# A change to a kernel

A Trainium2 kernel in raw Bass. Each change is traced through the code before it is run; then its result is given, and at the end why.

## The inputs

From the reference program:

~~~python
D_MODEL = 1024
BATCH = 1
SEQ = 256
DEPTH = 2
N_EVEN = (DEPTH + 1) // 2
N_ODD = DEPTH // 2
N_Q_HEADS = 8
N_KV_HEADS = 2
HEAD_DIM = 64
Q_GROUP = N_Q_HEADS // N_KV_HEADS
WINDOW = 128
ATTN_BLOCK = 128
ALIBI_MAX = 8.0
CONV_WIDTH_B = D_MODEL // 2
CONV_GROUPS_B = 8
CONV_K_B = 3
Q_DIM = N_Q_HEADS * HEAD_DIM
KV_DIM = N_KV_HEADS * HEAD_DIM
EVEN_IN = Q_DIM + 2 * KV_DIM + 3 * CONV_WIDTH_B
EVEN_MIX = Q_DIM + CONV_WIDTH_B
EVEN_SPLITS = (Q_DIM, Q_DIM + KV_DIM, Q_DIM + 2 * KV_DIM, Q_DIM + 2 * KV_DIM + CONV_WIDTH_B, Q_DIM + 2 * KV_DIM + 2 * CONV_WIDTH_B)
LRU_WIDTH = D_MODEL
LRU_HEADS = 8
LRU_HEAD_DIM = LRU_WIDTH // LRU_HEADS
CONV_K_C = 4
LRU_C = 8.0
D_FF = (D_MODEL * 7) // 2
N_EXPERTS = 8
TOP_K = 2
MOE_BLOCK = 128
NORM_EPS = 1e-6
NEG_INF = -1e30
ROPE_THETA = 10000.0
Q_BLOCK = 128
BIG = 1e9
NSA_HEADS = 8
NSA_KV_GROUPS = 2
NSA_HEADS_PER_GROUP = NSA_HEADS // NSA_KV_GROUPS
CMP_BLOCK = 32
CMP_STRIDE = 16
CMP_HIDDEN = 256
SLC_BLOCK = 64
SLC_TOPK = 16
def setup_inputs(seed=0):
    out = dict(first_inputs(seed))
    for name, value in second_inputs(seed + 1).items():
        if name != "x":
            out[name + "_2"] = value
    return out
def setup_inputs(seed=0):
    import zlib
    import numpy as np
    out = dict(_drawn_inputs(seed))
    spreads = {}
    factors = {'hy_q_gain': 6.118,
     'hy_k_gain': 2.854,
     'rg_gate_a_b': 50.456,
     'rg_gate_x_b': 28.748,
     'cmp_pos_k_2': 32.298,
     'cmp_pos_v_2': 3.238,
     'diff_lk1_2': 5.555,
     'diff_lk2_2': 8.0,
     'sgu_norm_2': 7.964,
     'b_merge_2': 8.0,
     'hy_sinks': 8.0,
     'diff_subln_2': 2.954}
    for name, (base, spread) in spreads.items():
        noise = np.random.default_rng([zlib.crc32(name.encode()), seed]).standard_normal(out[name].shape)
        drawn = base * np.exp(spread * noise) if base else spread * noise
        out[name] = __import__('jax').numpy.asarray(drawn.astype(out[name].dtype))
    for name, factor in factors.items():
        out[name] = (out[name] * factor).astype(out[name].dtype)
    return out
~~~

## The kernel

This version passes the check below. Parts that the changes do not touch are left out, as marked.

~~~python
import math
from contextlib import ExitStack
import numpy as np
import concourse.bass as bass
from concourse import mybir
F32 = mybir.dt.float32
I32 = mybir.dt.int32
U32 = mybir.dt.uint32
ACT = mybir.ActivationFunctionType
ALU = mybir.AluOpType
AX = mybir.AxisListType
P = 128
D = 1024
KT = D // P
T = 256
# ... lines 16 to 19 left out
SLOTS = 6
# ... lines 21 to 24 left out
CAP = 84
# ... lines 26 to 76 left out
def fused_two_blocks(nc, ins, out):
# ... lines 78 to 80 left out
    with ExitStack() as ctx:
# ... lines 82 to 84 left out
        def sem(name):
            if name not in sems:
                sems[name] = ctx.enter_context(nc.semaphore(name))
            return sems[name]
        X = sb("x_res", [P, TT_, D])
        hT = sb("h_feat", [P, KT, T])
        ring = sb("weight_ring", [P, SLOTS, SLOTW])
        PJ = sb("proj", [P, 7680])
        ST = sb("stage", [P, 5120])
        TT = sb("heads_feat", [P, 6144])
        SG = sb("merge_gates", [P, 6144])
        GT = sb("gelu_tmp", [P, 2048])
        SC = sb("scores", [P, 2, 4, T])
# ... lines 98 to 108 left out
        router_w = sb("router_w", [P, KT, NEXP])
        gates = sb("moe_gates", [P, TT_, NEXP])
        wga = sb("nsa_gate_w", [P, KT, 24])
        GA = sb("nsa_gates", [P, TT_, 24])
        posr = sb("cmp_pos_rows", [32, 2, P])
        posT = sb("cmp_pos_cols", [P, 2, 32])
        cmp_sum = sb("cmp_sum", [P, 64])
        w2k = sb("cmp_w2k", [P, 2, 2, HD])
        w2v = sb("cmp_w2v", [P, 2, HD])
        hid = sb("cmp_hidden", [P, 2, 2, 2 * NCMP])
        hidv = sb("cmp_hidden_rep", [P, 2, 2, 4, 32])
# ... lines 120 to 125 stand in the diff
            SG[:, i * SLOTW:(i + 1) * SLOTW] for i in range(3)] + [PJ[:, 1536 + i * SLOTW:1536 + (i + 1) * SLOTW] for i in range(3)]
        GM = TT[:, 0:NEXP * T]
        hcur = TT[:, 2048:2048 + KT * CAP].rearrange("p (k c) -> p k c", k=KT)
        gcur = TT[:, 3072:3072 + T]
        ycur = TT[:, 4096:4096 + D]
        yfeat = TT[:, 5120:5120 + KT * CAP].rearrange("p (d c) -> p d c", d=KT)
        rank = small[:, 360:376].rearrange("p (t e) -> p t e", t=TT_)
        picked = small[:, 376:392].rearrange("p (t e) -> p t e", t=TT_)
        count8 = small[:, 392:400]
        iotac = PJ[:, 1408:1408 + CAP]
        tri = TT[:, 3328:3328 + P]
# ... lines 137 to 142 left out
        HB = SC[:, 0, :, :].rearrange("p (a f) t -> p a f t", a=2)
# ... lines 144 to 146 left out
        TH = GT[:, 0:1024].rearrange("p (a n) -> p a n", a=2)
        THS = GT[:, 0:4 * CAP]
        AAS = GT[:, 1024:1024 + 4 * CAP]
        AA = GT[:, 1024:2048].rearrange("p (a n) -> p a n", a=2)
# ... lines 151 to 155 left out
        SGv = SG[:, :].rearrange("p (n t) -> p n t", t=T)
        PJ2 = PJ[:, :].rearrange("p (t c) -> p t c", t=TT_)
# ... lines 158 to 160 left out
        QKV = PJ[:, 0:1536].rearrange("p (t c) -> p t c", t=TT_)
        HYC = PJ[:, 1536:1536 + 3072].rearrange("p (n t) -> p n t", t=T)
        HYX = PJ[:, 4608:4608 + 4 * 258].rearrange("p (n t) -> p n t", t=258)
        BM = SG[:, 0:2048].rearrange("p (h s) -> p h s", h=8)
        RY = PJ[:, 0:2048].rearrange("p (n t) -> p n t", t=T)
        RX = PJ[:, 2048:2048 + 8 * 259].rearrange("p (n t) -> p n t", t=259)
        RC = PJ[:, 4608:4608 + 2048].rearrange("p (n t) -> p n t", t=T)
# ... lines 168 to 229 left out
        norm_powers = [i for i, n in enumerate(POWER_ORDER) if n == "norm"]
# ... lines 231 to 252 left out
        def w_slot(q):
            return ring[:, q % SLOTS, :]
# ... lines 255 to 264 left out
        def _(sp):
            def load(q, src, shape=None, ecount=None):
                if ecount is not None or q >= SLOTS:
                    sp.wait_ge(sem("slots_used"), q - SLOTS + 1 + (0 if ecount is None else ecount))
# ... lines 269 to 271 left out
                sp.dma_start(dst, src).then_inc(sem(f"slot_in{q % SLOTS}"), 16)
# ... lines 273 to 282 left out
            def experts(wg, wu, wd):
# ... lines 284 to 288 left out
                def step(e, s, x, held_step=False):
                    for j in range(2):
                        load(q0 + j, columns_of(wg, e, s, j), 4, x)
                    for j in range(2):
                        if not (held_step and 2 + j == HELD_SLOT):
                            load(q0 + 2 + j, columns_of(wu, e, s, j), 4, x)
                    for j in range(2):
                        load(q0 + 4 + j, rows_of(e, s, j), 2, x)
# ... lines 297 to 307 left out
            def ffn(name, wg, wu, wd, steps):
                q0 = SLOT[name]
                def expert(e):
                    ec = 0
                    def step(s, b, x):
                        load(b, up(wg, e, s), KT, x)
                        load(b + 1, up(wu, e, s), KT, x)
                        load(b + 2, down(wd, e, s - 1, steps), 2, x)
# ... lines 316 to 324 left out
            def overflow(wg, wu, wd, steps):
                def put(q, src, k, extra, wait):
                    if wait:
                        sp.wait_ge(sem("slots_used_over"), q - SLOTS + 1 + extra)
                    sp.dma_start(w_slot(q).rearrange("p (k n) -> p k n", k=k), src).then_inc(
                        sem(f"slot_in_over{q % SLOTS}"), 16)
                sp.wait_ge(sem("slots_used"), SLOT["in0"])
                with sp.Fori(0, NEXP) as e:
# ... lines 333 to 336 left out
                    def step(s, b, x):
                        put(b, up(wg, e, s), KT, x, b >= SLOTS)
                        put(b + 1, up(wu, e, s), KT, x, b + 1 >= SLOTS)
                        put(b + 2, down(wd, e, s - 1, steps), 2, x, b + 2 >= SLOTS)
# ... lines 341 to 355 left out
            sp.wait_ge(sem("slots_used"), SLOT["ffn0"] + 1)
# ... lines 357 to 390 left out
        def _(pool):
# ... lines 392 to 424 left out
            def held_to_ring():
                q = SLOT["moe"] + HELD_STEP * SLOTS + HELD_SLOT
                for e in range(NEXP):
                    pool.wait_ge(sem(f"held_in{e}"), 16)
                    pool.wait_ge(sem("slots_used"), q + e * MOE_SLOTS - SLOTS + 1)
                    pool.tensor_copy(w_slot(q), held[e]).then_inc(sem(f"slot_in{q % SLOTS}"), 16)
# ... lines 431 to 487 left out
        def _(pe):
            n_act, n_dve, n_slot = [0], [0], [0]
            def act_job(emit, slot_job=False):
# ... lines 491 to 493 left out
                emit(ps[:, n % 2, :]).then_inc(sem("slots_used" if slot_job else "act_full"), 1)
                n_act[0] += 1
            def dve_job(emit, slot_job=False):
                n = n_dve[0]
                if n >= 2:
                    pe.wait_ge(sem("dve_drained"), n - 1)
                emit(ps[:, 2 + n % 2, :]).then_inc(sem("slots_used" if slot_job else "dve_full"), 1)
                n_dve[0] += 1
            def slot():
                q = n_slot[0]
                pe.wait_ge(sem(f"slot_in{q % SLOTS}"), 16 * (q // SLOTS + 1))
                n_slot[0] += 1
                return w_slot(q)
# ... lines 507 to 514 left out
            def paired(out_, lhs, rhs, start, stop):
                for c in (0, 64):
                    mm = pe.matmul(out_[c:c + 64], lhs[:, c:c + 64], rhs, start=start, stop=stop)
                return mm
            def token_major(lhs, w, n=COLS, kt=KT):
                def emit(bank):
                    for t in range(TT_):
                        for k in range(kt):
                            mm = (paired if n < P else pe.matmul)(bank[:, t * n:(t + 1) * n], lhs(k, t), w[:, k, :],
# ... lines 524 to 534 left out
            def h_tok(k, t):
                return hT[:, k, t * P:(t + 1) * P]
            def h_all(k):
                return hT[:, k, :]
# ... lines 539 to 548 left out
            def h_of(i):
                def part(k, t, first):
                    if first and k % 4 == 0:
                        pe.wait_ge(sem("dve_drained"), JOB[f"norm{i}"] + 2 * t + k // 4 + 1)
# ... lines 553 to 565 left out
            def start_stage(i, half):
                h, n = h_of(i), n_act[0]
                banks = [ps[:, (n + j) % 2, :] for j in range(2)]
# ... lines 569 to 576 left out
                half(h, w[0], banks[0], 1, True).then_inc(sem("slots_used"), 1)
                half(h, w[1], banks[1], 1, False).then_inc(sem("slots_used"), 1)
                n_act[0] += 2
            def out_stage(lhs, by_feature=False):
                ws = []
                def out_cols(t, c):
                    return ps[:, 4 + 2 * t + c // 2, (c % 2) * COLS:(c % 2 + 1) * COLS]
                if by_feature:
                    ws = [slot().rearrange("p (k n) -> p k n", k=KT) for c in range(4)]
                    for k in range(KT):
                        for c in range(4):
                            mm = pe.matmul(out_cols(0, c), lhs(k, 0, c == 0), ws[c][:, k, :],
                                           start=(k == 0 and c % 2 == 0), stop=(k == KT - 1), skip_group_check=True)
                    mm.then_inc(sem("y_first_full"), 1)
                for t in range(1 if by_feature else 0, TT_):
                    for c in range(4):
                        if t == 0:
                            ws.append(slot().rearrange("p (k n) -> p k n", k=KT))
                        for k in range(KT):
                            mm = pe.matmul(out_cols(t, c), lhs(k, t, c == 0), ws[c][:, k, :],
                                           start=(k == 0), stop=(k == KT - 1))
                        if t == 1:
# ... lines 599 to 605 stand in the diff
            def gate_up(q, s, rounds, wait, rhs=hT, n=T, over=""):
                for b in range(2):
                    w = landed(q + b, rounds, over).rearrange("p (k n) -> p k n", k=KT)
                    if b == 0 and wait is not None:
                        pe.wait_ge(sem("hidden_ready" + over), wait)
                    bank = ps[:, 2 * (s % 2) + b, :]
                    for m in range(2):
                        for k in range(KT):
# ... lines 614 to 619 stand in the diff
                for f in range(2):
                    for t in range(TT_):
                        for h in range(2):
                            mm = pe.matmul(ps[:, 4 + 2 * t + h, :], HB[:, s % 2, f, t * P:(t + 1) * P],
                                           w[:, f, h * 512:(h + 1) * 512],
                                           start=(start and f == 0), stop=(stop and f == 1))
                mm.then_inc(sem("slots_used" + over), 1)
            def down_last(q, s):
                qs = (q, q + 1)
                w = []
                for t in range(TT_):
                    for j in range(2):
                        if t == 0:
                            w.append(landed(qs[j], 0).rearrange("p (f n) -> p f n", f=2))
                            pe.wait_ge(sem("hidden_ready"), steps_done[0] + s + j + 1)
                        for f in range(2):
                            for h in range(2):
                                mm = pe.matmul(ps[:, 4 + 2 * t + h, :], HB[:, (s + j) % 2, f, t * P:(t + 1) * P],
                                               w[j][:, f, h * 512:(h + 1) * 512], start=False, stop=(j == 1 and f == 1))
                        if t == 1:
                            mm.then_inc(sem("slots_used"), 1)
                        elif j == 1:
                            mm.then_inc(sem("y_first_full"), 1)
            def ffn(name, steps, after):
                q0 = SLOT[name]
                assert q0 == n_slot[0]
                a0, y0 = steps_done[0], experts_done[0]
                pe.wait_ge(sem("act_drained"), n_act[0])
                h = h_of(after)
                norm(after, 0)
                w = [landed(q0, 0).rearrange("p (k n) -> p k n", k=KT)]
                feature_half(h, w[0], ps[:, 0, :], 0, True)
                norm(after, 1)
                w.append(landed(q0 + 1, 0).rearrange("p (k n) -> p k n", k=KT))
                feature_half(h, w[1], ps[:, 1, :], 0, False)
                for b in range(2):
                    feature_half(h, w[b], ps[:, b, :], 1, b == 0).then_inc(sem("slots_used"), 1)
                gate_up(q0 + 2, 1, 0, a0 if a0 else None)
# ... lines 658 to 675 stand in the diff
                assert q0 == n_slot[0]
                pe.wait_ge(sem("act_drained"), n_act[0])
                pe.wait_ge(sem("dve_drained"), n_dve[0])
                def columns_by_tokens(b, banks, n, e):
                    for j in range(2):
                        w = landed(q0 + b + j, n).rearrange("p (k n) -> p k n", k=4)
                        if j == 0 and len(banks) == 1:
                            pe.wait_ge(sem("gate_sums_read"), n + 1)
                        elif len(banks) == 1:
                            pe.wait_ge(sem("tokens_ready"), e * 2 + 2)
# ... lines 686 to 688 left out
                        for m in range(4):
                            out_ = ps[:, banks[m // each], m % each * CAP:(m % each + 1) * CAP]
                            for k in range(4):
                                for c in (0, 64):
                                    mm = pe.matmul(out_[c:c + 64], w[:, k, m * P + c:m * P + c + 64],
                                                   hcur[:, 4 * j + k, :], start=(j == 0 and m % each == 0 and k == 0),
                                                   stop=(j == 1 and k == 3), skip_group_check=True)
                            if len(banks) == 2 and j == 1 and m == 1:
                                mm.then_inc(sem("up_half_full"), 1)
                        mm.then_inc(sem("slots_used"), 1)
                def down_wide(b, n):
                    for j in range(2):
                        w = landed(q0 + b + j, n).rearrange("p (f n) -> p f n", f=2)
                        pe.wait_ge(sem("expert_hidden"), n * 2 + 2 + j)
                        for f in range(2):
                            for d in range(KT):
                                for c in (0, 64):
                                    mm = pe.matmul(ps[c:c + 64, 4 + d // 4, (d % 4) * CAP:(d % 4 + 1) * CAP],
                                                   w[:, f, d * P + c:d * P + c + 64], HBS[:, 2 * j + f, :],
                                                   start=False, stop=(j == 1 and f == 1), skip_group_check=True)
                        mm.then_inc(sem("slots_used"), 1)
                def gather(e):
                    pe.wait_ge(sem("selection_ready"), e + 1)
                    for k in range(KT):
                        for t in range(TT_):
                            for c in (0, 64):
                                mm = pe.matmul(ps[c:c + 64, k // 4, k % 4 * CAP:(k % 4 + 1) * CAP],
                                               XN[:, t, k * P + c:k * P + c + 64], selcur[:, t, :],
                                               start=(k % 4 == 0 and t == 0), stop=(t == 1), skip_group_check=True)
                        if k % 4 == 3:
                            mm.then_inc(sem("gathered"), 1)
                def gate_matrices():
                    pe.wait_ge(sem("selection_gates_ready"), 1)
                    for e in range(NEXP):
                        b = (2, 3, 6, 7)[e // 2]
                        for t in range(TT_):
                            mm = pe.transpose(ps[0:CAP, b, (e % 2) * T + t * P:(e % 2) * T + (t + 1) * P], SELG[:, t, e, :],
# ... lines 726 to 728 left out
                def step(n, e):
                    columns_by_tokens(0, (0,), n, e)
                    columns_by_tokens(2, (1, 2), n, e)
                    down_wide(4, n)
                def turn(e):
                    pe.wait_ge(sem("expert_out_copied"), e + 1)
                    pe.wait_ge(sem("scatter_added"), e * 2 + 2)
                    for d in range(KT):
                        mm = pe.transpose(ps[0:CAP, 6 + d // 4, (d % 4) * P:(d % 4 + 1) * P], yfeat[:, d, :], ident[:, :])
                    mm.then_inc(sem("expert_out_turned"), 1)
                def scatter(t, e):
# ... lines 740 to 743 left out
                    for h in range(2):
                        mm = pe.matmul(ps[:, (6, 2)[t] + h, :], gcur[0:CAP, t * P:(t + 1) * P],
# ... lines 746 to 750 left out
                with pe.Fori(0, STEPS_M) as i:
                    step(i, 0)
                gate_matrices()
                with pe.Fori(0, NEXP - 1) as e:
# ... lines 755 to 761 left out
                    with pe.Fori(0, STEPS_M) as i:
                        step(e * STEPS_M + i + STEPS_M, e + 1)
# ... lines 764 to 769 left out
                experts_done[0] += 1
            def overflow(steps):
                o = "_over"
                with pe.Fori(0, NEXP) as e:
                    es, ea = e * (3 * steps // SLOTS), e * steps
                    pe.wait_ge(sem("ffn_out_over"), e + 1)
                    gate_up(0, 0, es, None, over=o)
                    gate_up(2, 1, es, None, over=o)
                    down(4, 0, es, ea + 1, True, False, o)
                    with pe.Fori(0, (steps - 2) // 2) as i:
                        for j in range(2):
                            s = 2 + j
                            x = ea + i * 2
                            gate_up(3 * s - 1, s, es + i, s - 1 + x, over=o)
                            down(3 * s + 1, s - 1, es + i, s + x, False, False, o)
                    down(3 * steps - 1, steps - 1, es, steps + ea, False, True, o)
            def ffn_drained():
                pe.wait_ge(sem("hidden_ready"), steps_done[0])
# ... lines 788 to 855 left out
            pe.wait_ge(sem("dve_drained"), JOB["hy_pv_end"])
# ... lines 857 to 889 left out
            pe.wait_ge(sem("dve_drained"), JOB["norm3"] + 2)
            router(0)
            norm(3, 1, 1)
            pe.wait_ge(sem("dve_drained"), JOB["norm3_end"])
# ... lines 894 to 896 left out
            def ranks(bank):
                pe.matmul(bank[:, 0:16], tri, picked.rearrange("p t e -> p (t e)"), start=True, stop=False,
                          skip_group_check=True)
# ... lines 900 to 910 left out
            for l in range(L2):
# ... lines 912 to 938 left out
                def emit(bank):
                    for k in range(8):
                        for j in range(4):
# ... lines 942 to 944 left out
                            if k == 7 and j < 3:
                                mm.then_inc(sem("slots_used"), 1)
# ... lines 947 to 1026 left out
                def meanwhile(i):
                    fill(FILL["units"][i + 1])
                    if i == TURN_AT:
                        pe.wait_ge(sem("nsa_ready"), 4 * (l + 1))
                        pe.wait_ge(sem("dve_drained"), sgu_done)
# ... lines 1032 to 1035 left out
                for n, i in enumerate(BRANCH_ORDER):
# ... lines 1037 to 1053 left out
        def _(act):
            n_job = [0]
            n_full = [0]
            def drain(move, q=None):
                n = n_job[0]
# ... lines 1059 to 1061 left out
                else:
                    act.wait_ge(sem("slots_used"), q + 1)
                move(ps[:, n % 2, :]).then_inc(sem("act_drained"), 1)
                n_job[0] += 1
            def copy(out_, in_):
                return act.activation(out_, in_, ACT.Copy)
            norms = [0]
            def sum_squares(t):
                act.activation(GT[:, 0:D], X[:, t, :], ACT.Square, accum_out=ssq[:, t:t + 1]).then_inc(
                    sem("sum_squares"), 1)
                act.wait_ge(sem("sum_squares"), 2 * norms[0] + t + 1)
            def norm(first_sem, first, second_sem, second):
                act.wait_ge(sem(first_sem), first)
                sum_squares(0)
                act.wait_ge(sem("rstd_ready"), norm_powers[2 * norms[0]] + 1)
                act.activation(XN[:, 0, :], X[:, 0, :], ACT.Copy, scale=rstd[:, 0:1]).then_inc(sem("xn_ready"), 1)
# ... lines 1078 to 1084 stand in the diff
                    act.wait_ge(sem("gate_ready" + over), ready)
                act.activation(TH[:, s % 2, :], ps[:, 2 * (s % 2), 0:n], ACT.Tanh, scale=0.5).then_inc(
                    sem("tanh_ready" + over), 1)
            def ffn(name, steps):
# ... lines 1089 to 1101 stand in the diff
                    act.memzero(ps[:, 4:6, 0:4 * CAP]).then_inc(sem("expert_sums_clear"), 1)
                def steps(e):
                    with act.Fori(0, STEPS_M) as i:
                        n = e * STEPS_M + i
                        act.wait_ge(sem("slots_used"), q0 + 2 + n * 6)
                        act.wait_ge(sem("gate_sums_read"), n + 1)
                        act.activation(THS, ps[:, 0, 0:4 * CAP], ACT.Tanh, scale=0.5).then_inc(sem("gate_tanh"), 1)
                def sums_out(e):
                    act.wait_ge(sem("slots_used"), q0 + MOE_SLOTS + e * MOE_SLOTS)
                    act.activation(yfeat, ps[:, 4:6, 0:4 * CAP].rearrange("p a (d c) -> p a d c", d=4),
                                   ACT.Copy).then_inc(sem("expert_out_copied"), 1)
                def rows_out(e):
                    act.wait_ge(sem("expert_out_turned"), e + 1)
                    act.activation(ycur[0:CAP, :], ps[0:CAP, 6:8, :].rearrange("p a b -> p (a b)"),
# ... lines 1116 to 1119 left out
                for j in range(2):
                    act.wait_ge(sem("gate_matrices_full"), j + 1)
                    act.activation(GM[0:CAP, 4 * j * T:4 * (j + 1) * T],
                                   ps[0:CAP, (2, 6)[j]:(4, 8)[j], :].rearrange("p a b -> p (a b)"), ACT.Copy).then_inc(
                        sem("gate_matrices_copied"), 1)
                with act.Fori(0, NEXP - 1) as e:
# ... lines 1126 to 1132 left out
            def overflow(steps):
                o = "_over"
                with act.Fori(0, NEXP) as e:
                    es, ea = e * (3 * steps), e * steps
                    act.wait_ge(sem("ffn_out_over"), e + 1)
                    step(0, 0 + es, None, over=o)
                    step(1, 2 + es, None, over=o)
                    with act.Fori(0, (steps - 2) // 2) as i:
                        for j in range(2):
                            s = 2 + j
                            step(s, 3 * s - 1 + es + i * 6, s - 1 + ea + i * 2, over=o)
            units = [0]
            def attention(kinds, sinks=False, between=None):
# ... lines 1146 to 1161 left out
                for i, (kd, t, g) in enumerate(todo):
                    u = u0 + i
                    for j in range(t + 1):
                        if u >= 2 and j == 0:
                            act.wait_ge(sem("dve_full"), pv_full[u - 2])
                        drain(lambda bank: copy(PT[:, u % 2, j * 512:(j + 1) * 512], bank))
# ... lines 1168 to 1174 left out
            drain(lambda bank: copy(COL[:, 0:na], bank[:, 0:na]))
            def hy_in(i):
                c = HY_ORDER[i]
                if i < 3:
                    drain(lambda bank: copy(QKV[:, :, c * COLS:(c + 1) * COLS],
                                            bank.rearrange("p (t n) -> p t n", t=2)), SLOT["hy_in"] + i)
                else:
                    drain(lambda bank: copy(HYC[:, 2 * (c - 3):2 * (c - 3) + 2, :],
# ... lines 1183 to 1185 left out
            drain(lambda bank: copy(COL[:, P:P + nb], bank[:, 0:nb]))
            act.wait_ge(sem("act_drained"), JOB["params_b_end"])
            act.activation(HCOL[:, 0:na], COL[:, 0:na], ACT.Copy, scale=0.5).then_inc(sem("half_cols"), 1)
            act.activation(HCOL[:, P:P + nb], COL[:, P:P + nb], ACT.Copy, scale=0.5).then_inc(sem("half_cols"), 1)
            act.wait_ge(sem("half_cols"), 2)
            for j in range(3):
                drain(lambda bank: copy(TTv[:, 2 * j:2 * j + 2, :], bank.rearrange("p (m n) -> p m n", m=2)))
            attention(1, True, lambda i: hy_in({-1: 7, 2: 8}[i]) if i in (-1, 2) else None)
            for j in range(2):
                drain(lambda bank: copy(TTv[:, 8 + 2 * j:10 + 2 * j, :], bank.rearrange("p (m n) -> p m n", m=2)))
# ... lines 1196 to 1200 left out
            def x_part(c):
                drain(lambda bank: copy(RX[:, 2 * c:2 * c + 2, 3:259], bank.rearrange("p (m n) -> p m n", m=2)),
                      SLOT["rg_x"] + c)
            def y_part(c):
                def move(bank):
                    copy(PJ[:, 512 * c:512 * c + 512], bank)
                    return act.activation(RG[:, 512 * c:512 * c + 512], bank, ACT.Square, scale=math.sqrt(0.044715))
                drain(move, SLOT["rg_y"] + c)
            def y_tanh(c):
                act.wait_ge(sem("rg_gelu_in"), c + 1)
                g = RG[:, 512 * c:512 * c + 512]
                act.activation(g, g, ACT.Tanh, scale=GELU_C).then_inc(sem("rg_gelu_tanh"), 1)
            TR = SG[:, 0:2048].rearrange("p (h t) -> p h t", h=8)
            TI = SG[:, 2048:4096].rearrange("p (h t) -> p h t", h=8)
            TA = SG[:, 4096:6144].rearrange("p (h t) -> p h t", h=8)
            def gate_part(h):
                def gates_of(bank):
                    act.activation(TR[:, h, :], bank[:, 0:T], ACT.Tanh, scale=0.5, bias=half("rg_gate_a_b", h))
# ... lines 1219 to 1222 left out
                act.wait_ge(sem("act_drained"), n_job[0])
# ... lines 1224 to 1249 left out
            for l in range(L2):
# ... lines 1251 to 1265 left out
                def inputs(c, q):
                    drain(lambda bank: copy(PJ2[:, :, c * COLS:(c + 1) * COLS],
# ... lines 1268 to 1273 left out
                def fill(count):
                    for _ in range(count):
                        c = filled[0] - N_Z
                        def move(bank):
                            for m in range(2):
                                x = act.activation(SGv[:, 2 * c + m, :], bank[:, m * T:(m + 1) * T], ACT.Tanh,
                                                   scale=0.5, bias=half("b_merge_2", 24 * l + 2 * c + m))
                            return x
                        if c < 0:
                            def z_part(bank, i=filled[0]):
                                z = bank.rearrange("p (t n) -> p t n", t=2)
                                copy(PJ2[:, :, 2816 + COLS * i:2816 + COLS * (i + 1)], z)
                                return act.activation(GZ[:, :, COLS * i:COLS * (i + 1)], z, ACT.Square,
                                                      scale=math.sqrt(0.044715))
# ... lines 1288 to 1291 left out
                drain(lambda bank: copy(posT[:, :, :], bank[:, 0:64].rearrange("p (i j) -> p i j", i=2)))
                for j in range(12):
                    drain(lambda bank: copy(TTv[:, 2 * j:2 * j + 2, :], bank.rearrange("p (m n) -> p m n", m=2)))
# ... lines 1295 to 1298 left out
                drain(lambda bank: copy(CR, bank[:, 0:COLS]), SLOT[f"cmp{l}"] + 3)
                def hidden(bank):
                    v = bank[:, 0:2 * 64].rearrange("p (m i g n) -> p m i g n", m=2, i=2, g=2)
                    for i in range(2):
                        x = copy(hid[:, i, :, :].rearrange("p m (g n) -> p m g n", g=2), v[:, :, i, :, 0:NCMP])
# ... lines 1304 to 1306 left out
                act.activation(GT[:, 256:376], GT[:, 256:376], ACT.Tanh, scale=GELU_C).then_inc(sem("cmp_gelu_tanh"), 1)
                fill(FILL["gelu"])
                drain(lambda bank: copy(SWT[:, :, :], bank.rearrange("p (g s) -> p g s", g=4)))
                drain(lambda bank: copy(kcT[:, :], bank[:, 0:30]))
                def diag(bank):
                    for g in range(2):
                        for h in range(4):
                            x = copy(VB[32 * h:32 * h + 32, g, h, :], bank[32 * h:32 * h + 32, g * HD:(g + 1) * HD])
# ... lines 1315 to 1319 left out
                act.activation(GZ, GZ, ACT.Tanh, scale=GELU_C).then_inc(sem("sgu_gelu_tanh"), 1)
                fill(FILL["softmax"])
                for i in range(4):
                    drain(lambda bank: copy(PT[:, 0, i * P:(i + 1) * P], bank[:, 0:P]))
# ... lines 1324 to 1328 left out
                def turned(j):
                    drain(lambda bank: copy(TTv[:, 2 * j:2 * j + 2, :], bank.rearrange("p (m n) -> p m n", m=2)))
# ... lines 1331 to 1340 left out
                if l == L2 - 1:
                    act.dma_start(SG[:, 0:D], ins["final_norm_2"].partition_broadcast(P)).then_inc(sem("final_gain_in"), 16)
# ... lines 1343 to 1348 left out
        def _(dve):
            n_job = [0]
            links = [0]
            def link(ins_):
                links[0] += 1
                ins_.then_inc(sem("dve_linked"), 1)
                dve.wait_ge(sem("dve_linked"), links[0])
            n_full = [0]
            def drain(move, q=None, extra=None):
                n = n_job[0]
# ... lines 1359 to 1361 left out
                else:
                    dve.wait_ge(sem("slots_used"), q + 1)
                if extra is not None:
                    extra(ps[:, 2 + n % 2, :])
                move(ps[:, 2 + n % 2, :]).then_inc(sem("dve_drained"), 1)
                n_job[0] += 1
            norms, powers = [0], [0]
            def tt(o, a, b, op):
                return dve.tensor_tensor(o, a, b, op)
            def stt(o, a, s, b, op0, op1):
                return dve.scalar_tensor_tensor(out=o, in0=a, scalar=s, in1=b, op0=op0, op1=op1)
            def power(out_, sums, n, name, eps=EPS):
                dve.tensor_scalar(out_, sums, 1.0 / n, eps, ALU.mult, ALU.add).then_inc(sem("ms_ready"), 1)
# ... lines 1375 to 1377 left out
                dve.wait_ge(sem("sum_squares"), 2 * norms[0] + t + 1)
# ... lines 1379 to 1381 left out
            def norm(gain, second=None, between=None):
                def turned(t):
                    for j in range(2):
                        g = COL[:, gain + 4 * j:gain + 4 * j + 4].unsqueeze(2).to_broadcast([P, 4, P])
                        drain(lambda bank: tt(hT[:, 4 * j:4 * j + 4, t * P:(t + 1) * P],
# ... lines 1387 to 1400 left out
            firsts, outs = [0], [0]
            def y_half(t, scale):
                return stt(X[:, t, :], ps[:, 4 + 2 * t:6 + 2 * t, :].rearrange("p a b -> p (a b)"), scale, X[:, t, :],
                           ALU.mult, ALU.add)
            def first_half(scale):
                firsts[0] += 1
                dve.wait_ge(sem("y_first_full"), firsts[0])
                y_half(0, scale).then_inc(sem("x_first_ready"), 1)
            def out_stage(scale, name, gain, between=None):
                first_half(scale)
                def second():
# ... lines 1412 to 1418 stand in the diff
                stt(AA[:, p, :], TH[:, p, :], 1.0, ps[:, 2 * p, 0:n], ALU.add, ALU.mult).then_inc(
                    sem("gate_ready" + over), 1)
                dve.wait_ge(sem("gate_ready" + over), done + 1)
                dve.wait_ge(sem("slots_used" + over), q + 2)
                h = HB[:, p, :, :].rearrange("p f t -> p (f t)")
                tt(h, AA[:, p, :], ps[:, 2 * p + 1, 0:n], ALU.mult).then_inc(sem("hidden_ready" + over), 1)
            def flush(gate, name, done):
                for t in range(TT_):
                    r = y_half(t, gate(t))
                r.then_inc(sem(name), 1)
# ... lines 1429 to 1443 stand in the diff
                    dve.wait_ge(sem("slots_used"), q0 + 3 * steps)
                    y_half(1, 0.5).then_inc(sem("ffn_out"), 1)
                return second
            def moe(meanwhile):
                q0 = SLOT["moe"]
                for name in ("scatter_added", "gate_sums_read", "expert_hidden"):
                    dve.engine_nop().then_inc(sem(name), 1)
                hidden = HBS.rearrange("p f c -> p (f c)")
                def added(t, e):
                    dve.wait_ge(sem("scatter_full"), e * 2 + t + 1)
                    y = ps[:, (6, 2)[t]:(8, 4)[t], :].rearrange("p a b -> p (a b)")
# ... lines 1455 to 1460 left out
                def tokens(e):
                    g0 = at["norm_ffn"] + 8
                    for b in range(2):
                        dve.wait_ge(sem("gathered"), e * 2 + b + 1)
                        tt(hcur[:, 4 * b:4 * b + 4, :], ps[:, b, 0:4 * CAP].rearrange("p (k c) -> p k c", k=4),
                               COL[:, g0 + 4 * b:g0 + 4 * b + 4].unsqueeze(2).to_broadcast([P, 4, CAP]),
                           ALU.mult).then_inc(sem("tokens_ready"), 1)
                def steps(e):
                    with dve.Fori(0, STEPS_M) as i:
# ... lines 1470 to 1472 left out
                        stt(AAS, THS, 1.0, ps[:, 0, 0:4 * CAP], ALU.add, ALU.mult).then_inc(sem("gate_sums_read"), 1)
                        dve.wait_ge(sem("gate_sums_read"), n + 2)
                        dve.wait_ge(sem("up_half_full"), n + 1)
                        tt(hidden[:, 0:2 * CAP], AAS[:, 0:2 * CAP], ps[:, 1, 0:2 * CAP], ALU.mult).then_inc(
                            sem("expert_hidden"), 1)
                        dve.wait_ge(sem("slots_used"), q0 + 4 + n * 6)
                        tt(hidden[:, 2 * CAP:4 * CAP], AAS[:, 2 * CAP:4 * CAP], ps[:, 2, 0:2 * CAP],
# ... lines 1480 to 1495 left out
                with dve.Fori(0, NEXP - 1) as e:
# ... lines 1497 to 1502 left out
                outs_done[0] += 1
                added(1, NEXP).then_inc(sem("ffn_out"), 1)
                dve.wait_ge(sem("ffn_out"), outs_done[0])
                dve.wait_ge(sem("scatter_added"), 2 * NEXP + 2)
            def overflow(steps):
# ... lines 1508 to 1512 left out
                with dve.Fori(0, NEXP) as e:
                    es, ea = e * (3 * steps), e * steps
                    step(0, 0 + es, 0 + ea, over=o)
                    step(1, 2 + es, 1 + ea, over=o)
                    with dve.Fori(0, (steps - 2) // 2) as i:
                        for j in range(2):
                            s = 2 + j
                            step(s, 3 * s - 1 + es + i * 6, s + ea + i * 2, over=o)
# ... lines 1521 to 1523 left out
            def attention(kinds, mask_of, finish, sinks=False):
                u0 = units[0]
                todo = [(kd, t, g) for kd in range(kinds) for t in range(TT_) for g in range(2)]
                def masked(i):
# ... lines 1528 to 1535 left out
                    stt(s, ps[:, 4 + 2 * b:6 + 2 * b, :].rearrange("p a (c n) -> p (a c) n", c=2)[:, :, 0:nk],
# ... lines 1537 to 1539 left out
                    if sinks:
# ... lines 1541 to 1543 left out
                        link(tt(sks[:, b, :].rearrange("p (r c) -> p r c", r=2), sk, mv, ALU.subtract))
# ... lines 1545 to 1547 left out
                for i, (kd, t, g) in enumerate(todo):
# ... lines 1549 to 1660 left out
            def gelu_of(i):
                y, g = PJ[:, i * 512:(i + 1) * 512], RG[:, i * 512:(i + 1) * 512]
                dve.wait_ge(sem("act_drained"), JOB["rg_mix"] + RG_ORDER.index(f"y{i}") + 1)
                stt(g, g, 1.0, y, ALU.add, ALU.mult).then_inc(sem("rg_gelu_in"), 1)
# ... lines 1665 to 1704 left out
            def top_two(t):
                drain(lambda bank: dve.tensor_copy(lg[:, t, :], bank[:, 0:NEXP]))
                dve.wait_ge(sem("dve_drained"), n_job[0])
# ... lines 1708 to 1717 left out
            tt(e2, top8[:, :, 1], top8[:, :, 0], ALU.subtract).then_inc(sem("moe_gate_arg"), 1)
            def gate_weights():
# ... lines 1720 to 1729 left out
                dve.wait_ge(sem("dve_drained"), n_job[0])
                dve.tensor_scalar(over_i[:, :], over_f, float(CAP), None, ALU.is_gt).then_inc(sem("overflow_known"), 1)
            drain(lambda bank: dve.tensor_copy(small[:, 360:376], bank[:, 0:16]))
            dve.wait_ge(sem("dve_drained"), n_job[0])
# ... lines 1734 to 1746 left out
            for l in range(L2):
# ... lines 1748 to 1826 left out
                dve.wait_ge(sem("dve_drained"), n_job[0])
                link(dve.tensor_reduce(cmx, pc, AX.X, ALU.max))
                tt(pc, pc, cmx.unsqueeze(3).to_broadcast([P, 2, 8, NCMP]), ALU.subtract).then_inc(sem("cmp_shifted"), 1)
                z = PJ2[:, :, 2816:3840]
                dve.wait_ge(sem("act_drained"), JOB[f"fill_gelu{l}_end"])
                stt(GZ, GZ, 1.0, z, ALU.add, ALU.mult).then_inc(sem("sgu_gelu_in"), 1)
# ... lines 1833 to 1841 left out
                stt(z, GZ, 1.0, z, ALU.add, ALU.mult).then_inc(sem("sgu_z_ready"), 1)
# ... lines 1843 to 1846 left out
                dve.wait_ge(sem("dve_drained"), n_job[0])
# ... lines 1848 to 1851 left out
                for t in range(TT_):
                    stt(v[:, t, :], v[:, t, :], vrs[:, t, 0:1], sgn_row, ALU.mult, ALU.mult).then_inc(
# ... lines 1854 to 1861 left out
                def finish(kd, t, g, b):
                    if kd < 2:
# ... lines 1864 to 1868 left out
                        dve.wait_ge(sem("dve_drained"), n_job[0])
# ... lines 1870 to 1880 left out
                    dve.wait_ge(sem("dve_drained"), n_job[0])
# ... lines 1882 to 1894 left out
                for n, i in enumerate(BRANCH_ORDER):
# ... lines 1896 to 1899 left out
                    for c in range(4):
# ... lines 1901 to 1903 left out
                        drain(lambda bank: stt(tmp, g, 1.0, bank.rearrange("p (m t) -> p m t", m=2), ALU.add, ALU.mult),
                              SLOT[f"branch{l}"] + 2 * n + c // 2 if c % 2 else None)
                        dve.wait_ge(sem("dve_drained"), n_job[0])
# ... lines 1907 to 1911 left out
            dve.wait_ge(sem("final_gain_in"), 16)
            for t in range(TT_):
# ... lines 1914 to 1917 left out
                stt(XN[:, t, :], X[:, t, :], rstd[:, t:t + 1], SG[:, 0:D], ALU.mult, ALU.mult).then_inc(sem("y_ready"), 1)
# ... lines 1919 to 1943 left out
~~~

## The check

Each version is built for the chip and then run in the instruction-level simulator with its race detector on. The run must end, and the outputs must be finite and agree with the reference within bounds. A version can fail by a data race, a semaphore race, a deadlock, NaN or inf, wrong values, a read of memory that it has not written, or a refusal by the build. The simulator fills memory that was never written with NaN and refuses most reads of bytes that still belong to an earlier tile. The race detector takes semaphore waits and drains, with what follows from them, as order. Queue order serves between TensorE's matmuls and transposes, except in the row-tile case below; on another engine it does not order a compute instruction's write after an earlier compute instruction's read, whatever the distance. It also counts as data races, when nothing orders them, two engines on one PSUM bank and 32-partition quadrant, reads included; two matmuls from different row tiles of one tiling mode into one bank and quadrant; and two Pool instructions in which different Q7 cores both read or both write the same 16 partitions, the cores being counted from each operand's start partition. A wait on an engine's compute instruction covers its earlier compute instructions. Most reads of SBUF or PSUM bytes last written under another tensor's name are refused, padding included.

## Change 1, to the kernel above

~~~diff
--- before.py
+++ after.py
@@ -120,6 +120,10 @@
         kcT = sb("cmp_keys", [P, 2 * NCMP])
         VB = sb("cmp_values_diag", [P, 2, 4, HD])
         ps = ctx.enter_context(nc.psum_tensor("ps", [P, 8, 512], F32))
+        WS = PJ[:, 0:4096].rearrange("p (b m k n) -> p b m k n", b=2, m=4, k=4)
+        HS = PJ[:, 4096:6144].rearrange("p (m k n) -> p m k n", m=4, k=4)
+        PR = (PJ[:, 6144:7680], SG[:, 0:1536])
+        GU = SG[:, 1536:2560].rearrange("p (b c) -> p b c", b=2)
         selcur = TT[:, 2720:2720 + TT_ * CAP].rearrange("p (t c) -> p t c", t=TT_)
         SELG = PJ[:, 0:TT_ * NEXP * CAP].rearrange("p (t e c) -> p t e c", t=TT_, e=NEXP)
         held = [PT[:, :, :].rearrange("p a n -> p (a n)"), ST[:, 2048:4096]] + [
@@ -599,7 +603,7 @@
                             mm.then_inc(sem("slots_used"), 1)
                         elif c == 3:
                             mm.then_inc(sem("y_first_full"), 1)
-            steps_done, experts_done = [0], [0]
+            steps_done, experts_done, seven_done, calls = [0], [0], [0], [0]
             def landed(q, rounds, over=""):
                 pe.wait_ge(sem(f"slot_in{over}{q % SLOTS}"), rounds * 16 + 16 * (q // SLOTS + 1))
                 return w_slot(q)
@@ -614,6 +618,27 @@
                             mm = pe.matmul(bank[:, m * n:(m + 1) * n], w[:, k, m * P:(m + 1) * P], rhs[:, k, :],
                                            start=(k == 0), stop=(k == KT - 1))
                     mm.then_inc(sem("slots_used" + over), 1)
+            def seven(q, s, rounds, z, ready):
+                for b, name in ((0, "gate_copied"), (1, "up_copied")):
+                    w = landed(q + b, rounds).rearrange("p (j k i n) -> p j k i n", j=2, k=4, i=2)
+                    if b == 1:
+                        pe.wait_ge(sem("hidden_ready"), ready)
+                    pe.wait_ge(sem(name), z * 2 + 2)
+                    for n, (lhs, rhs) in enumerate((
+                            (w[:, 0, :, 0, :], hT[:, 0:4, 0:P]), (w[:, 1, :, 0, :], hT[:, 4:8, 0:P]),
+                            (w[:, 1, :, 1, :], HS[:, 3, :, :]), (WS[:, b, 0, :, :], HS[:, 0, :, :]),
+                            (WS[:, b, 1, :, :], HS[:, 1, :, :]), (WS[:, b, 3, :, :], hT[:, 4:8, P:2 * P]),
+                            (WS[:, b, 2, :, :], HS[:, 2, :, :]))):
+                        if n == 3:
+                            pe.wait_ge(sem("weights_summed"), z * 2 + b + 1)
+                        out_ = ps[:, 2 * b + n // 4, n % 4 * P:(n % 4 + 1) * P]
+                        for k in range(4):
+                            for c in (0, 64):
+                                mm = pe.matmul(out_[c:c + 64], lhs[:, k, c:c + 64], rhs[:, k, :],
+                                               start=(n % 4 == 0 and k == 0), stop=(k == 3), skip_group_check=True)
+                        if n == 3:
+                            mm.then_inc(sem("products_half_full"), 1)
+                    mm.then_inc(sem("slots_used"), 1)
             def down(q, s, rounds, ready, start, stop, over=""):
                 w = landed(q, rounds, over).rearrange("p (f n) -> p f n", f=2)
                 pe.wait_ge(sem("hidden_ready" + over), ready)
@@ -658,18 +683,23 @@
                 if y0:
                     pe.wait_ge(sem("ffn_out"), y0)
                 down(q0 + 4, 0, 0, a0 + 1, True, False)
+                z0 = seven_done[0] - 2
+                pe.wait_ge(sem("hidden_ready"), a0 + 1)
+                calls[0] += 1
+                pe.wait_ge(sem("tokens_summed"), calls[0])
                 with pe.Fori(0, (steps - 3) // 2) as i:
                     for j in range(2):
                         s = 2 + j
-                        gate_up(q0 + 3 * s - 1, s, i, a0 + s - 1 + i * 2)
+                        seven(q0 + 3 * s - 1, s, i, z0 + s + i * 2, a0 + s + i * 2)
                         down(q0 + 3 * s + 1, s - 1, i, a0 + s + i * 2, False, False)
                 for s in range(2 + (steps - 3) // 2 * 2, steps):
-                    gate_up(q0 + 3 * s - 1, s, 0, a0 + s - 1)
+                    seven(q0 + 3 * s - 1, s, 0, z0 + s, a0 + s)
                     if s < steps - 1:
                         down(q0 + 3 * s + 1, s - 1, 0, a0 + s, False, False)
                 down_last(q0 + 3 * steps - 2, steps - 2)
                 n_slot[0] += 3 * steps
                 steps_done[0] += steps
+                seven_done[0] += steps - 2
                 experts_done[0] += 1
             def moe():
                 q0 = SLOT["moe"]
@@ -1078,7 +1108,21 @@
                 act.wait_ge(sem(second_sem), second)
                 sum_squares(1)
                 norms[0] += 1
-            steps_done = [0]
+            steps_done, seven_done = [0], [0]
+            def products(b, q, z):
+                name = ("gate_copied", "up_copied")[b]
+                if b == 1:
+                    act.wait_ge(sem("up_combined"), z + 1)
+                act.wait_ge(sem("products_half_full"), z * 2 + b + 1)
+                copy(PR[b][:, 0:512], ps[:, 2 * b, :]).then_inc(sem(name), 1)
+                act.wait_ge(sem("slots_used"), q + 1 + b)
+                copy(PR[b][:, 512:896], ps[:, 2 * b + 1, 0:384]).then_inc(sem(name), 1)
+            def seven(s, q, z, ready):
+                products(0, q, z)
+                act.wait_ge(sem("gate_combined"), z + 1)
+                act.wait_ge(sem("gate_ready"), ready)
+                act.activation(TH[:, s % 2, :], GU[:, 0, :], ACT.Tanh, scale=0.5).then_inc(sem("tanh_ready"), 1)
+                products(1, q, z)
             def step(s, q, ready, n=512, over=""):
                 act.wait_ge(sem("slots_used" + over), q + 1)
                 if ready is not None:
@@ -1089,13 +1133,15 @@
                 q0, a0 = SLOT[name], steps_done[0]
                 step(0, q0, a0 - 1 if a0 else None)
                 step(1, q0 + 2, a0 if a0 else None)
-                with act.Fori(0, (steps - 2) // 2) as i:
+                z0 = seven_done[0] - 2
+                with act.Fori(0, (steps - 3) // 2) as i:
                     for j in range(2):
                         s = 2 + j
-                        step(s, q0 + 3 * s - 1 + i * 6, a0 + s - 1 + i * 2)
-                for s in range(2 + (steps - 2) // 2 * 2, steps):
-                    step(s, q0 + 3 * s - 1, a0 + s - 1)
+                        seven(s, q0 + 3 * s - 1 + i * 6, z0 + s + i * 2, a0 + s - 1 + i * 2)
+                for s in range(2 + (steps - 3) // 2 * 2, steps):
+                    seven(s, q0 + 3 * s - 1, z0 + s, a0 + s - 1)
                 steps_done[0] += steps
+                seven_done[0] += steps - 2
             def moe():
                 q0 = SLOT["moe"]
                 def clear_sums():
@@ -1412,7 +1458,52 @@
                     dve.wait_ge(sem("slots_used"), SLOT[name] + 4)
                     y_half(1, scale).then_inc(sem("out_added"), 1)
                 norm(gain, second, between)
-            steps_done, outs_done = [0], [0]
+            steps_done, outs_done, seven_done = [0], [0], [0]
+            def token_sums():
+                dve.wait_ge(sem("dve_drained"), n_job[0])
+                h = hT[:, :, :].rearrange("p (j k) (l n) -> p j k l n", j=2, l=2)
+                link(tt(HS[:, 0, :, :], h[:, 0, :, 1, :], h[:, 0, :, 0, :], ALU.subtract))
+                link(tt(HS[:, 1, :, :], h[:, 1, :, 1, :], HS[:, 0, :, :], ALU.subtract))
+                tt(HS[:, 2, :, :], h[:, 1, :, 1, :], h[:, 0, :, 1, :], ALU.subtract)
+                tt(HS[:, 3, :, :], h[:, 1, :, 0, :], HS[:, 1, :, :], ALU.subtract).then_inc(sem("tokens_summed"), 1)
+            def weight_sums(b, q, rounds, z):
+                n = z * 4 + 2 * b
+                dve.wait_ge(sem(f"slot_in{q % SLOTS}"), rounds * 16 + 16 * (q // SLOTS + 1))
+                w = w_slot(q).rearrange("p (j k i n) -> p j k i n", j=2, k=4, i=2)
+                tt(WS[:, b, 0, :, :], w[:, 0, :, 1, :], w[:, 1, :, 1, :], ALU.add).then_inc(sem("weights_linked"), 1)
+                tt(WS[:, b, 2, :, :], w[:, 0, :, 0, :], w[:, 0, :, 1, :], ALU.subtract)
+                dve.wait_ge(sem("weights_linked"), n + 1)
+                tt(WS[:, b, 1, :, :], WS[:, b, 0, :, :], w[:, 0, :, 0, :], ALU.subtract).then_inc(sem("weights_linked"), 1)
+                dve.wait_ge(sem("weights_linked"), n + 2)
+                tt(WS[:, b, 3, :, :], w[:, 1, :, 0, :], WS[:, b, 1, :, :], ALU.subtract).then_inc(sem("weights_summed"), 1)
+            def combined(b, z):
+                n = z * 4 + 2 * b
+                dve.wait_ge(sem(("gate_copied", "up_copied")[b]), z * 2 + 4)
+                pr = PR[b].rearrange("p (a n) -> p a n", n=P)
+                by_three = PR[b].rearrange("p (a n) -> p a n", n=3 * P)[:, :, 0:P]
+                o = GU[:, b, :].rearrange("p (i l n) -> p i l n", i=2, l=2)
+                tt(pr[:, 7, :], pr[:, 0, :], pr[:, 4, :], ALU.add).then_inc(sem("products_linked"), 1)
+                dve.wait_ge(sem("products_linked"), n + 1)
+                tt(pr[:, 8:10, :], pr[:, 7:8, :].to_broadcast([P, 2, P]), by_three[:, 1:3, :], ALU.add).then_inc(
+                    sem("products_linked"), 1)
+                dve.wait_ge(sem("products_linked"), n + 2)
+                tt(o[:, :, 0, :], by_three[:, 0:4:3, :], pr[:, 1:3, :], ALU.add)
+                tt(o[:, :, 1, :], pr[:, 8:9, :].to_broadcast([P, 2, P]), pr[:, 5:7, :], ALU.add).then_inc(
+                    sem(("gate_combined", "up_combined")[b]), 1)
+            def seven(s, q, rounds, z, done, more):
+                p = s % 2
+                combined(0, z)
+                if more:
+                    weight_sums(0, q + 3, rounds, z + 1)
+                dve.wait_ge(sem("tanh_ready"), done + 1)
+                stt(AA[:, p, :], TH[:, p, :], 1.0, GU[:, 0, :], ALU.add, ALU.mult).then_inc(sem("gate_ready"), 1)
+                combined(1, z)
+                dve.wait_ge(sem("gate_ready"), done + 1)
+                dve.wait_ge(sem("up_combined"), z + 2)
+                tt(HB[:, p, :, :].rearrange("p f t -> p (f t)"), AA[:, p, :], GU[:, 1, :], ALU.mult).then_inc(
+                    sem("hidden_ready"), 1)
+                if more:
+                    weight_sums(1, q + 4, rounds, z + 1)
             def step(s, q, done, n=512, over=""):
                 p = s % 2
                 dve.wait_ge(sem("tanh_ready" + over), done + 1)
@@ -1429,15 +1520,24 @@
                 dve.wait_ge(sem(name), done)
             def ffn(name, steps):
                 q0, a0 = SLOT[name], steps_done[0]
+                if not a0:
+                    dve.engine_nop().then_inc(sem("gate_copied"), 2)
+                    dve.engine_nop().then_inc(sem("up_copied"), 2)
+                    dve.engine_nop().then_inc(sem("up_combined"), 1)
+                z0 = seven_done[0] - 2
+                token_sums()
+                weight_sums(0, q0 + 5, 0, z0 + 2)
                 step(0, q0, a0)
+                weight_sums(1, q0 + 6, 0, z0 + 2)
                 step(1, q0 + 2, a0 + 1)
-                with dve.Fori(0, (steps - 2) // 2) as i:
+                with dve.Fori(0, (steps - 3) // 2) as i:
                     for j in range(2):
                         s = 2 + j
-                        step(s, q0 + 3 * s - 1 + i * 6, a0 + s + i * 2)
-                for s in range(2 + (steps - 2) // 2 * 2, steps):
-                    step(s, q0 + 3 * s - 1, a0 + s)
+                        seven(s, q0 + 3 * s - 1, i, z0 + s + i * 2, a0 + s + i * 2, True)
+                for s in range(2 + (steps - 3) // 2 * 2, steps):
+                    seven(s, q0 + 3 * s - 1, 0, z0 + s, a0 + s, s < steps - 1)
                 steps_done[0] += steps
+                seven_done[0] += steps - 2
                 outs_done[0] += 1
                 first_half(0.5)
                 def second():
~~~

### Trace

1. Hunks in order.
- Views: `WS` = PJ[0:4096], `HS` = PJ[4096:6144], `PR` = PJ[6144:7680] and SG[0:1536], `GU` = SG[1536:2560].
- PE counters, then PE `seven`: fourteen 128-column products over banks 0 to 3; semaphores `gate_copied`, `up_copied`, `weights_summed`, `products_half_full`.
- PE `ffn`: waits `tokens_summed`, uses `seven` for steps from 2 on, loop length (steps-3)//2.
- ACT `products` and `seven`: PSUM to `PR`, tanh from `GU`; ACT `ffn` follows.
- DVE `token_sums`, `weight_sums`, `combined`, `seven`; DVE `ffn` seeds three semaphores with `engine_nop`.

2. Algebra. With A11=w[0,0], A21=w[0,1], A12=w[1,0], A22=w[1,1] (contraction half j, feature half i), `WS` holds 0: A21+A22, 1: WS0-A11, 2: A11-A21, 3: A12-WS1. `HS` holds 0: B12-B11, 1: B22-HS0, 2: B22-B12, 3: B21-HS1. This is Winograd's form with the fourth token sum negated. The products land as blocks 0 to 6: A11B11, A12B21, A22·HS3, WS0·HS0, WS1·HS1, WS3·B22, WS2·HS2. Block 7 = 0+4; `by_three[:, 1:3]` is blocks 3 and 6, so block 8 = 7+3 and block 9 = 7+6. `by_three[:, 0:4:3]` is blocks 0 and 9; outputs at l=0 are 0+1 and 9+2, at l=1 are 8+5 and 8+6. All four quadrants are right, and `(i l n)` matches the old order of feature half times 256 tokens.

3. Do the `start` flags lose sums? In bank 2b, `start` is set only at n=0, k=0, for c=0 and c=64. The Trainium skill's PSUM page says that the first such matmul clears the bank's bits on the quadrants written, and that later matmuls overwrite where the bit is clear. c=0 covers two quadrants and c=64 the other two. Products 1, 2 and 3 use disjoint columns. Bank 2b+1 starts at n=4. Correct.

4. Counts at the first trip, s=2, z=0. PE waits `gate_copied` >= 2, met by the DVE seed. ACT adds only after `products_half_full` >= 1, which PE raises past that wait, so the increments are ordered. DVE waits `gate_copied` >= 4. ACT waits `up_combined` >= 1, met by the seed. Middle, z=5: PE waits 12 = 2 + 10, ten copies from five earlier trips. With steps=14 the loop has 5 trips, s=2..11, and the tail is s=12, 13; the last z is z0+13=11, and z0 becomes 10 for the next call, so its first z is 12. The counts agree.

5. Are banks free? Banks 0 and 1 at s=2 follow `hidden_ready` >= a0+1; banks 2 and 3 wait `hidden_ready` >= a0+2. Later gate banks wait `gate_copied`, up banks wait `up_copied`, both copies each. ACT reads bank 2b when its fourth product is complete, while PE writes 2b+1. Different banks, so no collision.

6. Could slots block? At s, `weight_sums(0, q + 3, ...)` needs the load that reuses slot q-3; `weight_sums(1, q + 4, ...)` reuses q-2. PE has released both by then. `rounds` advances six slots per trip. Slot reads by DVE end before `weights_summed`, which PE awaits before `slots_used`. `WS[b]` is rewritten after `combined(b, z)` waited for the second copy, hence after the last product. No cycle appears.

7. DVE chains: the `weights_linked` values n+1 and n+2 run 1,2 then 3,4, then 5,6; `products_linked` likewise. `up_combined` >= z+2 includes the seed. The final `o` write carries the increment and covers the earlier one. `GU[:, 0]` is rewritten after ACT's tanh, which DVE awaited. Closed.

8. Who else owns these bytes? PJ[2048:4120] is also `RX`, whose columns 0:3 are not written by `x_part`; the line that fills them is left out, so no finding is drawn from it.

9. SG is more telling. ACT holds `if l == L2 - 1:` then `act.dma_start(SG[:, 0:D], ins["final_norm_2"]...).then_inc(sem("final_gain_in"), 16)`, with D = 1024. DVE at the end waits `final_gain_in` >= 16 and multiplies by `SG[:, 0:D]`. `PR[1]` is SG[0:1536], so ACT's `copy(PR[b][:, 0:512], ...)` and `[512:896]` write, and `combined(1, z)` writes blocks 7 to 9 at 896:1280, all over or across the gain row.

10. On which side of the last `ffn` does the DMA stand? The call itself is left out. The test on l sits inside the layer loop; a load issued after the last layer's work would need no such test, so it most plausibly precedes that layer's `ffn`, to hide the load behind it. No printed wait on `final_gain_in` precedes `products`; only the final DVE wait is printed. The DMA engines then write SG[0:1024] while ACT and DVE use `PR[1]`, and issue from ACT's own queue does not order a DMA's landing against later activations.

11. Is the other placement safe? If the DMA followed `ffn` directly, ACT's last act there is `products(1, ...)`, after which DVE still runs `combined(1, z)` on SG[0:1280]. The DMA would race with those reads and writes unless a further wait lay in the missing lines. Either likely placement leaves an unordered pair. Before the change the feed-forward step touched only GT, SC and PSUM, so the early load was harmless.

12. Weighing. The algebra, counts, banks and slot waits hold. The weak point is the final gain row in SG[0:1024], loaded by DMA and not moved by the diff, against the new `PR[1]`. Even if the load landed first the gain would be overwritten and values wrong, but the race detector meets the unordered accesses before any comparison. The forecast is a data race, with the unseen position of the `ffn` call as the main uncertainty.

Verdict before the run: it fails with a data race (chance of passing: 14 in 100).

### Result

The version failed with a data race.

~~~text
RaceCondition: Single-core race (core 0)
WRITE(merge_gates) without proper synchronization with prior op WRITE(merge_gates) that updates final_gain_in to 16, but this WRITE only waited on final_gain_in >= 0. The prior op is SDMA packets on HWDGE queue of Activation (qActDynamicHW) engines 0,1,2,3,4,5,6,7,8,9,10,11,12,13,14,15 (#24 on engine 0).
Prior Instruction I-8272 : ACT DMACopy wait:S[sum_squares]>=16 out=[dt.float32@merge_gates_set:[[6144, 128], [1, 1024]]] in=[dt.float32@in_final_norm_2_set:[[0, 128], [1, 1024]]] queue=qActDynamicHW mode=Copy oob_is_err=True cce_op=AluOpType.bypass single_packet=False ant_dge_precooked=True  update:S[final_gain_in]+=16
Current Instruction I-8311 : ACT Activation wait:S[products_half_full]>=R[Activation_tmp_8308] out=[dt.float32@merge_gates_set:[[6144, 128], [1, 512]]] in=[dt.float32@ps_set+1024:[[4096, 128], [1, 512]], 0, 1, 0] func=ActivationFunctionType.Copy  update:S[up_copied]++1
~~~

## Trying a fix

Steps 9 and 10 found it. I-8272 loads `SG[:, 0:D]` after `sum_squares` >= 16; I-8311 writes columns 0:512 of `PR[1]` with `final_gain_in` waited only to 0. Moving load and reader past `GU`, to 2560:3584, leaves every new view alone.

~~~diff
--- before.py
+++ after.py
@@ -1386,5 +1386,5 @@
                 norm("x_first_ready", 4 + 2 * l, "out_added", 3 + l)
                 if l == L2 - 1:
-                    act.dma_start(SG[:, 0:D], ins["final_norm_2"].partition_broadcast(P)).then_inc(sem("final_gain_in"), 16)
+                    act.dma_start(SG[:, 2560:2560 + D], ins["final_norm_2"].partition_broadcast(P)).then_inc(sem("final_gain_in"), 16)
                 ffn(f"ffn{1 + l}", STEPS_2)
             act.wait_ge(sem("x_first_ready"), 3 + 2 * L2)
@@ -2016,5 +2016,5 @@
                 mean_square(t)
                 dve.wait_ge(sem("rstd_ready"), powers[0])
-                stt(XN[:, t, :], X[:, t, :], rstd[:, t:t + 1], SG[:, 0:D], ALU.mult, ALU.mult).then_inc(sem("y_ready"), 1)
+                stt(XN[:, t, :], X[:, t, :], rstd[:, t:t + 1], SG[:, 2560:2560 + D], ALU.mult, ALU.mult).then_inc(sem("y_ready"), 1)
 _OUT = (1, T, D)
 _NAMES = [
~~~

The gain row takes 2560:3584 of 6144 columns, clear of `PR[1]` and `GU`, so neither the load nor the final read touches the products. The columns held merge gates; the wait on `sum_squares` >= 16 likely follows their last reads, as it did for 0:1024. No count or space total changes. The risks are a left-out user of those columns and a fault elsewhere, such as the pad columns of `RX`. A pass is likely. Chance of passing: 82 in 100.

The patched version passed the check.

The pass confirms that the gain row at SG[2560:3584] collides with nothing the check sees; the patched version was not run on a chip. That `sum_squares` >= 16 follows the last gate reads of those columns was a guess at left-out lines, borne out only by the check's silence there. The patch cures the fault: load and reader moved together, the early load and the whole change stay, and no wait was added.

## Why change 1 failed

The deciding rule is on the Trainium skill's DMA page: a DMA's data has landed only at the full semaphore count. Issue from ACT's own queue does not order the landing before a later activation. Before the change the feed-forward steps kept tanh and the elementwise products in GT and SC, so the early load was harmless.

On a chip a late landing can spoil the products, and an early one leaves products in the gain row. A bare wait before the copy would still lose the gain (not run).

The trace in hindsight. The forecast was right. Steps 9 and 10 decided it, by setting the `final_norm_2` load against `PR[1]`.

Step 11 is false in "the feed-forward step touched only GT, SC and PSUM": it also read hT and the ring, and `y_half` wrote X. The point needed, that it left SG alone, holds on the printed lines.

In step 4 the "five earlier trips" are five steps, z=0 to 4, since a loop trip holds two steps; the counts hold.

Step 10 guessed the load's place from the layer test, since the `ffn` call is left out of the listing; the message, which names the load as the prior instruction, and the context lines of the patch, where `ffn(...)` follows the load, confirm it. The other order in step 11 was not run. The open doubt of step 8, `RX` columns 0:3, lies in PJ, whose views the patched version leaves as the change set them; its pass in the simulator shows no fault there.

To carry over. When a change puts scratch in a buffer that a phase formerly left alone, list every DMA into or out of that buffer that may be in flight during the phase. Compare column ranges, and where they overlap, find the wait on the DMA's semaphore that orders it before the first new write, directly or through a chain of waits, and check that loaded data is not needed after that write. A load issued after the phase must instead be ordered after the last use of the scratch.
